# A change to a kernel

A Trainium2 kernel in raw Bass. Each change is traced through the code before it is run; then its result is given, and at the end why.

## The inputs

From the reference program:

~~~python
D_MODEL = 2048
BATCH = 1
SEQ = 256
DEPTH = 1
ATTN_HEAD_DIM = 128
ATTN_HEADS = D_MODEL // ATTN_HEAD_DIM
ATTN_WIDTH = ATTN_HEADS * ATTN_HEAD_DIM
MOBA_BLOCK = 256
MOBA_TOPK = 3
QUERY_CHUNK = 32
SSM_EXPAND = 2
SSM_INNER = SSM_EXPAND * D_MODEL
SSM_HEAD_DIM = 64
SSM_HEADS = SSM_INNER // SSM_HEAD_DIM
SSM_GROUPS = 8
SSM_STATE = 128
SSM_CONV = 4
SSM_CHUNK = 128
SSM_CONV_DIM = SSM_INNER + 2 * SSM_GROUPS * SSM_STATE
N_BRANCHES = 2
D_FF = 4 * D_MODEL
IN_SPLITS = (ATTN_WIDTH, ATTN_WIDTH, ATTN_WIDTH, SSM_INNER, SSM_CONV_DIM, SSM_HEADS, N_BRANCHES * D_MODEL)
IN_COLS = 3 * ATTN_WIDTH + SSM_INNER + SSM_CONV_DIM + SSM_HEADS + N_BRANCHES * D_MODEL
EPS = 1e-6
NEG_INF = -1e30
kernel_name = "hybrid_moba_ssd_gated_block"
_drawn_inputs = setup_inputs
def setup_inputs(seed: int = 0) -> dict:
    key = jax.random.key(seed)
    ks = jax.random.split(key, 18)
    f32 = jnp.float32
    def normal(k, shape, scale):
        return jax.random.normal(k, shape, f32) * scale
    x = normal(ks[0], (BATCH, SEQ, D_MODEL), 1.0)
    mix_norm_w = 1.0 + normal(ks[1], (DEPTH, D_MODEL), 0.02)
    w_in = normal(ks[2], (DEPTH, D_MODEL, IN_COLS), D_MODEL ** -0.5)
    q_norm_w = 1.0 + normal(ks[3], (DEPTH, ATTN_HEAD_DIM), 0.02)
    k_norm_w = 1.0 + normal(ks[4], (DEPTH, ATTN_HEAD_DIM), 0.02)
    conv_w = normal(ks[5], (DEPTH, SSM_CONV, SSM_CONV_DIM), SSM_CONV ** -0.5)
    conv_b = normal(ks[6], (DEPTH, SSM_CONV_DIM), 0.01)
    dt0 = jnp.exp(jax.random.uniform(ks[7], (DEPTH, SSM_HEADS), f32, math.log(1e-3), math.log(1e-1)))
    dt_bias = dt0 + jnp.log(-jnp.expm1(-dt0))
    a_log = jnp.log(jax.random.uniform(ks[8], (DEPTH, SSM_HEADS), f32, 1.0, 16.0))
    d_skip = 1.0 + normal(ks[9], (DEPTH, SSM_HEADS), 0.02)
    ssm_norm_w = 1.0 + normal(ks[10], (DEPTH, SSM_INNER), 0.02)
    w_attn_out = normal(ks[11], (DEPTH, ATTN_WIDTH, D_MODEL), ATTN_WIDTH ** -0.5)
    w_ssm_out = normal(ks[12], (DEPTH, SSM_INNER, D_MODEL), SSM_INNER ** -0.5)
    w_out = normal(ks[13], (DEPTH, D_MODEL, D_MODEL), D_MODEL ** -0.5)
    mlp_norm_w = 1.0 + normal(ks[14], (DEPTH, D_MODEL), 0.02)
    w_up = normal(ks[15], (DEPTH, D_MODEL, D_FF), D_MODEL ** -0.5)
    w_down = normal(ks[16], (DEPTH, D_FF, D_MODEL), D_FF ** -0.5)
    return {"x": x, "mix_norm_w": mix_norm_w, "w_in": w_in, "q_norm_w": q_norm_w, "k_norm_w": k_norm_w,
            "conv_w": conv_w, "conv_b": conv_b, "dt_bias": dt_bias, "a_log": a_log, "d_skip": d_skip,
            "ssm_norm_w": ssm_norm_w, "w_attn_out": w_attn_out, "w_ssm_out": w_ssm_out, "w_out": w_out,
            "mlp_norm_w": mlp_norm_w, "w_up": w_up, "w_down": w_down}
def setup_inputs(seed=0):
    import zlib
    import numpy as np
    out = dict(_drawn_inputs(seed))
    spreads = {}
    factors = {'mix_norm_w': 3.267,
     'q_norm_w': 8.0,
     'k_norm_w': 8.0,
     'conv_b': 7.886,
     'd_skip': 200.0,
     'ssm_norm_w': 16.128,
     'mlp_norm_w': 10.126}
    for name, (base, spread) in spreads.items():
        noise = np.random.default_rng([zlib.crc32(name.encode()), seed]).standard_normal(out[name].shape)
        drawn = base * np.exp(spread * noise) if base else spread * noise
        out[name] = __import__('jax').numpy.asarray(drawn.astype(out[name].dtype))
    for name, factor in factors.items():
        out[name] = (out[name] * factor).astype(out[name].dtype)
    return out
~~~

## The kernel

This version passes the check below. Parts that the changes do not touch are left out, as marked.

~~~python
import concourse.bass as bass
from concourse import mybir
from contextlib import ExitStack
D = 2048
T = 256
P = 128
NTOK = T // P
HD = 128
NH = D // HD
INNER = 2 * D
SHD = 64
SNH = INNER // SHD
# ... lines 13 to 22 left out
COLS = 512
KT = D // P
UK = 2
US = KT // UK
SLOTS = 4
LEAD = 3
XLEAD = 2
B_QKV = 0
# ... lines 31 to 36 left out
def build(nc, x, mix_norm_w, w_in, q_norm_w, k_norm_w, conv_w, conv_b, dt_bias, a_log, d_skip, ssm_norm_w,
# ... lines 38 to 47 left out
    with ctx:
        BASE = 16512
        KB = 1024
        at = {"RAW": 0, "HI": 16 * KB, "LO": 32 * KB, "A": 48 * KB, "B": 80 * KB, "C": 112 * KB, "D": 144 * KB,
              "E": 164 * KB, "W": 180 * KB}
        def sb(name, region, off, shape, dt=f32):
            return nc.alloc_sbuf_tensor_at(name, shape, dt, offset=BASE + at[region] + off)
        raw = [sb(f"raw{s}", "RAW", 4096 * s, [P, UK, COLS]) for s in range(SLOTS)]
        whi = [sb(f"whi{s}", "HI", 4096 * s, [P, UK, COLS], f32r) for s in range(SLOTS)]
        wlo = [sb(f"wlo{s}", "LO", 4096 * s, [P, UK, COLS], f32r) for s in range(SLOTS)]
        xT_hi = sb("xT_hi", "A", 0, [P, KT, T], f32r)
        xT_lo = sb("xT_lo", "A", 16 * KB, [P, KT, T], f32r)
        gT_hi = sb("gT_hi", "A", 0, [P, KT, T], f32r)
        gT_lo = sb("gT_lo", "A", 16 * KB, [P, KT, T], f32r)
        aT_hi = sb("aT_hi", "B", 0, [P, KT, T], f32r)
        aT_lo = sb("aT_lo", "B", 16 * KB, [P, KT, T], f32r)
        sT_lo = sb("sT_lo", "B", 0, [P, 2 * KT, T], f32r)
        hT_hi = sb("hT_hi", "B", 0, [P, KT, T], f32r)
        hT_lo = sb("hT_lo", "B", 16 * KB, [P, KT, T], f32r)
        q_st = sb("q_st", "C", 0, [P, NTOK, COLS])
        k_st = sb("k_st", "C", 4 * KB, [P, NTOK, COLS])
        v_st = sb("v_st", "C", 8 * KB, [P, NTOK, COLS])
        sq = sb("sq", "C", 12 * KB, [P, 8, HD])
        qT = sb("qT", "C", 16 * KB, [P, 4, T])
        kT = sb("kT", "C", 20 * KB, [P, 4, T])
        prob = sb("prob", "C", 24 * KB, [P, 3 * P])
        probT = sb("probT", "C", 24 * KB + 1536, [P, 3 * P])
        dist = sb("dist", "C", 24 * KB + 3072, [P, 3 * P])
        dist_i = sb("dist_i", "C", 24 * KB + 4608, [P, 3 * P], i32)
# ... lines 77 to 79 left out
        fT_lo = sb("fT_lo", "C", 16 * KB, [P, KT, T], f32r)
        dtw = sb("dtw", "D", 0, [P, KT, SNH])
        dtw_hl = sb("dtw_hl", "D", 4 * KB, [P, KT, 2 * SNH], f32r)
        prow = sb("prow", "D", 12 * KB, [P, 4, P])
        BT = sb("BT", "D", 0, [P, GROUPS, T])
        CT = sb("CT", "D", 8 * KB, [P, GROUPS, T])
        sgate = sb("sgate", "D", 0, [P, NTOK, D])
        x_in = sb("x_in", "E", 0, [P, NTOK, D])
        c_st = [sb(f"c_st{i}", "E", 4 * KB * i, [P, NTOK, COLS]) for i in range(2)]
        cacc = sb("cacc", "E", 8 * KB, [P, 4, T])
        cT = sb("cT", "E", 12 * KB, [P, 4, T])
        merged = sb("merged", "E", 0, [P, NTOK, D])
        h = sb("h", "E", 0, [P, NTOK, D])
        arow = sb("arow", "W", 8 * KB, [P, HG, P])
        M = sb("M", "W", 0, [P, HG, P])
        zs = sb("zs", "W", 4 * KB, [P, NTOK, COLS])
        xf = sb("xf", "W", 12 * KB, [P, HG, SHD])
        xd = sb("xd", "W", 14 * KB, [P, HG, SHD])
        yoff = sb("yoff", "W", 16 * KB, [P, HG, SHD])
        BTg = sb("BTg", "W", 18 * KB, [P, T])
        CTg = sb("CTg", "W", 19 * KB, [P, T])
        cb01 = sb("cb01", "W", 20 * KB, [P, P])
        cbm = sb("cbm", "W", 20 * KB + 512, [P, P])
# ... lines 103 to 108 stand in the diff
        woff = [21 * KB]
        def small(name, shape, dt=f32):
            n = 4
            for s in shape[1:]:
                n *= s
            t = sb(name, "W", woff[0], shape, dt)
            woff[0] += -(-n // 32) * 32
            return t
        ident = small("ident", [P, P])
        tri = small("tri", [P, P])
        strict = small("strict", [P, P])
        tri_mid = sb("tri_mid", "W", 13 * KB, [P, P])
# ... lines 121 to 137 left out
        acumT = sb("acumT", "W", 12 * KB, [P, T])
# ... lines 139 to 146 left out
        hss = small("hss", [P, NTOK, 4])
        hs2 = small("hs2", [P, 2])
        rstd2 = small("rstd2", [P, 2])
        assert BASE + at["W"] + woff[0] <= 229344, (woff[0], 229344 - BASE - at["W"])
        dts = [sb(f"dts{i}", "C", 12 * KB + 512 * i, [P, NTOK, SNH]) for i in range(8)]
        xjunk = [sb(f"xjunk{t}", "B", 8 * KB * t, [P, D]) for t in range(NTOK)]
        X_BANK = [6, 7, 4, 5, 2, 3, 6, 7]
        ps = [ctx.enter_context(nc.psum_tensor(f"ps{i}", [P, 512], f32)) for i in range(8)]
        SETS = [(ps[0], ps[1]), (ps[2], ps[3]), (ps[4], ps[5])]
        def sem(name):
            return ctx.enter_context(nc.semaphore(name))
        raw_in = [sem(f"raw_in{s}") for s in range(SLOTS)]
        half_in = sem("half_in")
        half_hi = sem("half_hi")
        half_lo = sem("half_lo")
        hi_ready = sem("hi_ready")
        lo_ready = sem("lo_ready")
        unit_used = sem("unit_used")
        set_free = [sem(f"set_free{k}") for k in range(3)]
        x_loaded = [sem(f"x_loaded{c}") for c in range(5)]
# ... lines 167 to 172 stand in the diff
        mix_T = sem("mix_T")
        mix_ready = sem("mix_ready")
        par_T = sem("par_T")
        par_ready = sem("par_ready")
        x_T = sem("x_T")
        xT_hi_done = sem("xT_hi_done")
        xT_lo_done = sem("xT_lo_done")
# ... lines 180 to 280 left out
        def _(sp):
            def load_block(b, w, row0, col0):
                for s in range(SLOTS if isinstance(b, int) and b == 0 else 0, US):
                    sp.wait_ge(lo_ready, US * b + s - SLOTS + 1)
# ... lines 285 to 288 left out
            for kk in range(UK):
                sp.dma_start(raw[0][:, kk, :], w_in[kk * P:(kk + 1) * P, Q0:Q0 + COLS]) \
                    .then_inc((half_in, raw_in[0])[kk], 16)
# ... lines 292 to 298 left out
            load_block(B_QKV, w_in, 0, Q0)
            load_block(B_QKV + 1, w_in, 0, K0)
            load_block(B_QKV + 2, w_in, 0, V0)
# ... lines 302 to 305 left out
            with sp.Fori(1, 4) as g:
                load_block(B_QKV + 3 * g, w_in, 0, Q0 + g * COLS)
                load_block(B_QKV + 3 * g + 1, w_in, 0, K0 + g * COLS)
                load_block(B_QKV + 3 * g + 2, w_in, 0, V0 + g * COLS)
# ... lines 310 to 355 left out
        def _(pe):
            mm = nc.tensor.matmul
            def transpose(dst, src):
                return nc.tensor.transpose(dst, src, ident[:, :])
            def first_unit(hi, lo):
# ... lines 361 to 374 stand in the diff
                    pe.wait_ge(set_free[k], uses)
                for s in range(from_unit, US):
                    if ready:
                        ready(s)
                    pe.wait_ge(hi_ready, US * b + s + 1)
                    pe.wait_ge(lo_ready, US * b + s + 1)
                    sl = s % SLOTS
                    for t in range(NTOK):
                        for kk in range(UK):
                            kt = kt0 + s * UK + kk
                            dst = SETS[k][t][:, :]
                            xh = hi[:, kt, t * P:(t + 1) * P]
                            xl = lo[:, kt, t * P:(t + 1) * P]
                            mm(dst, xh, whi[sl][:, kk, :], start=(s == 0 and kk == 0), stop=False)
                            mm(dst, xh, wlo[sl][:, kk, :], start=False, stop=False)
                            last = mm(dst, xl, whi[sl][:, kk, :], start=False, stop=(s == US - 1 and kk == UK - 1))
                        if first and t == 0 and s == US - 1:
                            last.then_inc(first, 1)
                    last.then_inc(unit_used, 1)
                    for f in (after or {}).get(s, ()):
# ... lines 395 to 403 stand in the diff
                def f():
                    pe.wait_ge(x_loaded[i if i < 2 else i // 2 + 1], 16)
                    if i >= 6:
                        pe.wait_ge(xT_lo_done, 2 * (i - 5))
                    for kk in range(2):
                        for t in range(NTOK):
                            kt = 2 * i + kk
                            last = transpose(ps[X_BANK[i]][:, kk * T + t * P:kk * T + (t + 1) * P],
                                             x_in[:, t, kt * P:(kt + 1) * P])
# ... lines 413 to 421 stand in the diff
                    if later(n):
                        pe.wait_ge(probT_ready, n)
                    transpose(ps[7][:, P:2 * P], prob[:, 0:P])
                    transpose(ps[7][:, 2 * P:3 * P], prob[:, P:2 * P])
                    transpose(ps[7][:, 0:P], prob[:, 2 * P:3 * P]).then_inc(p_T, 1)
                return f
            def at_pv(n, hh, g):
                def f():
# ... lines 430 to 433 left out
                    mm(ps[6][:, 0:T], v_st[:, 0, hh * HD:(hh + 1) * HD], probT[:, 0:T], start=True, stop=False)
                    mm(ps[6][:, P:T], v_st[:, 1, hh * HD:(hh + 1) * HD], probT[:, T:T + P], start=False,
# ... lines 436 to 448 left out
            def at_scores(n, hh):
                def f():
                    if later(n):
                        pe.wait_ge(aT_lo_done, n)
                    mm(ps[6][:, 0:T], qT[:, hh, P:T], kT[:, hh, :], start=True, stop=True)
                    mm(ps[6][:, T:T + P], qT[:, hh, 0:P], kT[:, hh, 0:P], start=True, stop=True).then_inc(scores, 1)
                return f
            def qk_transposes(g):
                def f():
                    for i, (st, (ba, bb)) in enumerate(((q_st, SETS[0]), (k_st, SETS[1]))):
                        pe.wait_ge(qk_normed, 2 * g + i + 1)
                        pe.wait_ge(set_free[i], g + 1)
                        for hh in range(4):
                            for t in range(NTOK):
                                o = (hh % 2) * T + t * P
                                last = transpose((ba, bb)[hh // 2][:, o:o + P], st[:, t, hh * HD:(hh + 1) * HD])
                        last.then_inc(qk_T, 1)
                return f
            def par_transposes():
                pe.wait_ge(par_loaded, 16 * 7)
                pe.wait_ge(xT_lo_done, 6)
                nc.tensor.transpose(ps[4][:, 0:CW_C - MLP_C], prow[0:CW_C - MLP_C, 0, :],
                                    ident[0:CW_C - MLP_C, 0:CW_C - MLP_C])
                for i in range(2):
                    last = nc.tensor.transpose(ps[4][:, 128 * (i + 1):128 * (i + 1) + 96], prow[0:96, 1 + i, :],
                                               ident[0:96, 0:96])
                last.then_inc(par_T, 1)
            def dt_matmuls():
                pe.wait_ge(dtw_hi_done, 1)
                pe.wait_ge(dtw_lo_done, 1)
                mm(ps[6][:, 0:T], dtw_hl[:, 0, :], xT_hi[:, 0, :], start=True, stop=False)
                for kt in range(KT):
                    mm(ps[6][0:SNH, 0:T], dtw_hl[:, kt, 0:SNH], xT_lo[:, kt, :], start=False, stop=False)
                for kt in range(1, KT):
                    last = mm(ps[6][:, 0:T], dtw_hl[:, kt, :], xT_hi[:, kt, :], start=False, stop=(kt == KT - 1))
                last.then_inc(dt_mm, 1)
            def dt_transposes():
                pe.wait_ge(dtT_ready, 1)
                for t in range(NTOK):
                    last = transpose(ps[7][:, t * P:(t + 1) * P], dtT[:, t * P:(t + 1) * P])
                last.then_inc(dt_back, 1)
            def decay_matmuls():
                pe.wait_ge(dt_ready, 1)
                pe.wait_ge(mid_ready, 1)
                mm(ps[6][:, 0:SNH], strict[:, :], la[:, 0, :], start=True, stop=True)
                mm(ps[6][:, SNH:2 * SNH], tri[:, :], la[:, 1, :], start=True, stop=True)
                for c in range(NTOK):
                    mm(ps[6][:, (c + 2) * SNH:(c + 3) * SNH], tri_mid[:, :], la[:, c, :], start=True, stop=True)
                for c in range(NTOK):
                    last = mm(ps[6][0:SNH, T + c * P:T + (c + 1) * P], la[:, c, :], tri_mid[:, :], start=True,
                              stop=True)
                last.then_inc(dec_mm, 1)
            pe.wait_ge(mix_ready, 1)
            first_unit(xT_hi, xT_lo)
            x_transposes(XLEAD)()
            a = {s: [x_transposes(XLEAD + s)] for s in range(1, US - XLEAD)}
            a[6] = [par_transposes]
            stream(B_QKV, 0, 0, xT_hi, xT_lo, ready=lambda s: pe.wait_ge(xT_lo_done, 2 * s + 2), after=a, from_unit=1)
            stream(B_QKV + 1, 1, 0, xT_hi, xT_lo, after={0: [dt_matmuls], 1: [dt_transposes]})
            pe.wait_ge(par_ready, 1)
            stream(B_QKV + 2, 2, 0, xT_hi, xT_lo, after={1: [decay_matmuls], 4: [qk_transposes(0)]})
            pe.wait_ge(dec_exp, 1)
            def qkv_group(g):
# ... lines 512 to 514 left out
                stream(B_QKV + 3 * g, 0, g, xT_hi, xT_lo, after=a[0])
# ... lines 516 to 521 left out
            def conv_T(m, i, staged, backs):
                def f():
# ... lines 524 to 530 left out
                    for c in range(4):
                        for t in range(NTOK):
                            o = (c % 2) * T + t * P
                            last = transpose(ps[4 + c // 2][:, o:o + P], c_st[i][:, t, c * P:(c + 1) * P])
                    last.then_inc(c_T, 1)
                return f
            def conv_back(m, src):
                def f():
                    pe.wait_ge(c_silu, m + 1)
                    for t in range(NTOK):
                        for c in range(4):
                            last = transpose(ps[4 + t][:, c * P:(c + 1) * P], src[:, c, t * P:(t + 1) * P])
                    last.then_inc(c_back, 1)
# ... lines 544 to 563 left out
                def f():
                    pe.wait_ge(xf_ready, n)
                    pe.wait_ge(cb01_ready, g + 1)
                    if later(g):
                        pe.wait_ge(yo_done, g)
                    mm(ps[7][:, :], cb01[:, :], xd[:, :, :].rearrange("p h d -> p (h d)"), start=True,
                       stop=True).then_inc(off_mm, 1)
                return f
            def ssd_y(n, c, g):
                def f():
# ... lines 574 to 577 left out
                    for hh in range(HG):
                        last = mm(ps[6][:, hh * SHD:(hh + 1) * SHD], M[:, hh, :], xf[:, hh, :], start=True,
                                  stop=True)
                    last.then_inc(y_mm, 1)
# ... lines 582 to 605 left out
            def y_transposes(G, i):
                def f():
                    pe.wait_ge(y_copied, G + 1)
                    for c in range(4):
                        for t in range(NTOK):
                            o = (c % 2) * T + t * P
                            last = transpose(ps[4 + 2 * i + c // 2][:, o:o + P], y_st[i][:, t, c * P:(c + 1) * P])
                    last.then_inc(y_T, 1)
                return f
            with pe.Fori(0, 2) as i:
                for k in range(2):
                    jb = 2 * i + k
                    G = 2 * jb
                    stream(B_GATE + jb, k, 18 + i, xT_hi, xT_lo,
                           after={2: [y_transposes(G, 0)], 6: [y_transposes(G + 1, 1)]})
            def m_transposes(j):
                def f():
# ... lines 623 to 625 left out
                    for c in range(4):
                        for t in range(NTOK):
                            o = (c % 2) * T + t * P
                            last = transpose(ps[4 + c // 2][:, o:o + P], m_st[:, t, c * P:(c + 1) * P])
                    last.then_inc(m_T, 1)
# ... lines 631 to 639 left out
            def h_transposes(j):
                def f():
# ... lines 642 to 647 left out
                    for c in range(4):
                        for t in range(NTOK):
                            o = (c % 2) * T + t * P
                            last = transpose(ps[ba + c // 2][:, o:o + P],
                                             h[:, t, j * COLS + c * P:j * COLS + (c + 1) * P])
                    last.then_inc(h_T, 1)
# ... lines 654 to 662 left out
            def r_transposes(q, u):
                def f():
# ... lines 665 to 669 left out
                    for c in range(4):
                        for t in range(NTOK):
                            o = (c % 2) * T + t * P
                            last = transpose(ps[ba + c // 2][:, o:o + P], r_st[:, t, c * P:(c + 1) * P])
                    last.then_inc(r_T, 1)
# ... lines 675 to 700 left out
        def _(act):
            A = nc.scalar.activation
            def split(b, s):
                if s >= US:
                    b, s = b + 1, s - US
                act.wait_ge(raw_in[s % SLOTS], 16 * ((US // SLOTS) * b + s // SLOTS + 1))
# ... lines 707 to 714 stand in the diff
                        f()
            def block_done(b):
                act.wait_ge(unit_used, US * b + US)
            for c in range(2):
# ... lines 719 to 721 left out
            act.wait_ge(const_ready, 1)
            act.wait_ge(const_ready, 1)
            A(gss[:, :], ident[:, 0:2], ACT.Copy)
            act.wait_ge(mix_T, 1)
# ... lines 726 to 741 stand in the diff
            for i in range(1, LEAD):
                split(0, i)
            def x_squares():
                for t in range(NTOK):
                    A(xjunk[t][:, :], x_in[:, t, :], ACT.Square, accum_out=xss[:, t:t + 1]).then_inc(xsq_done, 1)
            def dtw_round():
                act.wait_ge(dtw_loaded, 16)
                A(dtw_hl[:, :, 0:SNH], dtw[:, :, :], ACT.Copy).then_inc(dtw_hi_done, 1)
            def par_copy():
                act.wait_ge(par_T, 1)
                A(par[:, MLP_C:CW_C], ps[4][:, 0:CW_C - MLP_C], ACT.Copy)
                A(par[:, CW_C:CW_C + 96], ps[4][:, 128:224], ACT.Copy)
                A(par[:, CW_C + 96:NPAR], ps[4][:, 256:352], ACT.Copy).then_inc(par_ready, 1)
            def evac_qk(g, i, st):
                def f():
                    block_done(B_QKV + 3 * g + i)
# ... lines 758 to 761 left out
                    A(st[:, 0, :], SETS[i][0][:, :], ACT.Copy, scale=rstd1[:, 0:1])
                    A(st[:, 1, :], SETS[i][1][:, :], ACT.Copy, scale=rstd1[:, 1:2]).then_inc(set_free[i], 1)
                return f
            def evac_v(g):
                def f():
                    block_done(B_QKV + 3 * g + 2)
                    if later(g):
                        act.wait_ge(pv, 4 * g)
                    A(v_st[:, 0, :], SETS[2][0][:, :], ACT.Copy, scale=rstd1[:, 0:1])
                    A(v_st[:, 1, :], SETS[2][1][:, :], ACT.Copy, scale=rstd1[:, 1:2]).then_inc(set_free[2], 1)
                return f
            def evac_qkT(g):
                def f():
                    for i, (dst, w) in enumerate(((qT, QN_C), (kT, KN_C))):
# ... lines 776 to 779 left out
                        A(dst[:, 0:2, :], heads(SETS[i][0][:, :], 2), ACT.Copy, scale=par[:, w:w + 1])
                        A(dst[:, 2:4, :], heads(SETS[i][1][:, :], 2), ACT.Copy, scale=par[:, w:w + 1]) \
# ... lines 782 to 784 left out
                def f():
                    act.wait_ge(maxed, 2 * n + 2)
                    if later(n):
                        act.wait_ge(normed, 2 * n)
                    A(prob[:, 0:T], prob[:, 0:T], ACT.Exp, bias=negmax[:, 0:1], accum_out=psum_[:, 0:1])
                    A(prob[:, T:T + P], prob[:, T:T + P], ACT.Exp, bias=negmax[:, 1:2],
                      accum_out=psum_[:, 1:2]).then_inc(expd, 1)
                return f
            def at_copy(n):
                def f():
                    act.wait_ge(p_T, n + 1)
                    if later(n):
                        act.wait_ge(pv, n)
                    A(probT[:, :], ps[7][:, 0:3 * P], ACT.Copy).then_inc(probT_ready, 1)
                return f
            def at_hi(n):
                def f():
                    act.wait_ge(pv, n + 1)
                    A(aT_hi[:, bass.ds(n, 1), :].rearrange("p a t -> p (a t)"), ps[6][:, 0:T], ACT.Copy) \
                        .then_inc(aT_hi_done, 1)
# ... lines 805 to 814 left out
            def dt_chain():
                act.wait_ge(dt_back, 1)
                act.wait_ge(rstd1_ready, 1)
                for t in range(NTOK):
                    A(dts[0][:, t, :], ps[7][:, t * P:t * P + SNH], ACT.Copy, scale=rstd1[:, t:t + 1])
                    i = A(dts[6][:, t, :], ps[7][:, t * P + SNH:(t + 1) * P], ACT.Copy, scale=rstd1[:, t:t + 1])
# ... lines 821 to 827 left out
            def dtT_copy():
                act.wait_ge(dt_mm, 1)
                A(dtT[:, :], ps[6][:, 0:T], ACT.Copy).then_inc(dtT_ready, 1)
            def dec_chain():
                act.wait_ge(dec_mm, 1)
                A(acum[:, :, :].rearrange("p c h -> p (c h)"), ps[6][:, 2 * SNH:4 * SNH], ACT.Copy)
                A(acumT[0:SNH, :], ps[6][0:SNH, T:2 * T], ACT.Copy)
                A(dtd[:, :], ps[6][:, 0:SNH], ACT.Exp)
                A(eac[:, :], ps[6][:, SNH:2 * SNH], ACT.Exp).then_inc(dec_exp, 1)
# ... lines 837 to 847 stand in the diff
                a = attention(4 * g - 4)
                steps(B_QKV + 3 * g, add(a[0], 7, evac_qk(g, 0, q_st)))
                steps(B_QKV + 3 * g + 1, add(a[1], 7, evac_qk(g, 1, k_st)))
                a[2].setdefault(4, []).insert(0, evac_qkT(g))
                steps(B_QKV + 3 * g + 2, add(a[2], 7, evac_v(g)))
# ... lines 853 to 855 left out
            def conv_evac(m, k, i):
                def f():
                    block_done(B_CONV + m)
                    if not (isinstance(m, int) and m < 2):
                        act.wait_ge(c_T, m - 1)
                    A(c_st[i][:, 0, :], SETS[k][0][:, :], ACT.Copy, scale=rstd1[:, 0:1])
                    A(c_st[i][:, 1, :], SETS[k][1][:, :], ACT.Copy, scale=rstd1[:, 1:2]).then_inc(set_free[k], 1)
# ... lines 863 to 875 left out
            def conv_silu(m, dst):
                def f():
                    act.wait_ge(c_tap, 12 * m + 12)
                    A(dst, cacc[:, :, :], ACT.Silu).then_inc(c_silu, 1)
                return f
            def conv_out(m):
                def f():
                    g = m - 4
                    act.wait_ge(c_back, g + 1)
                    A(xs[:, bass.ds(g, 1), 0, :].rearrange("p a n -> p (a n)"), ps[4][:, :], ACT.Copy)
                    A(xs[:, bass.ds(g, 1), 1, :].rearrange("p a n -> p (a n)"), ps[5][:, :], ACT.Copy) \
                        .then_inc(c_out, 1)
                return f
            def conv_work(m, dst, kind, evac_f, more=None):
                d = dict(more or {})
                add(d, 1, conv_first(m))
                add(d, 4, conv_silu(m, dst))
# ... lines 893 to 908 left out
                def f():
                    act.wait_ge(seg_done, n + 1)
                    A(M[:, :, :], M[:, :, :], ACT.Exp).then_inc(dec_done, 1)
                return f
            def z_sigmoid(b, g):
                def f():
                    block_done(b)
                    if later(g):
                        act.wait_ge(yz_done, g)
                        act.wait_ge(ysq_done, 2 * g)
                    for t in range(NTOK):
                        A(zs[:, t, :], SETS[0][t][:, :], ACT.Sigmoid, scale=rstd1[:, t:t + 1]).then_inc(z_sig, 1)
                return f
            def agate(b, j):
                def f():
                    block_done(b)
                    for t in range(NTOK):
                        i = A(merged[:, t, bass.ds(j * COLS, COLS)], SETS[1][t][:, :], ACT.Sigmoid,
                              scale=rstd1[:, t:t + 1])
                    i.then_inc(set_free[1], 1)
                return f
            def y_squares(g):
                def f():
                    act.wait_ge(yz_done, g + 1)
                    if later(g):
                        act.wait_ge(yrs_done, g)
                    for t in range(NTOK):
                        A(zs[:, t, :], xs[:, bass.ds(g, 1), t, :].rearrange("p a n -> p (a n)"), ACT.Square,
                          accum_out=gss[:, t:t + 1]).then_inc(ysq_done, 1)
# ... lines 938 to 954 left out
                def f():
                    block_done(b)
                    for t in range(NTOK):
                        i = A(sgate[:, t, bass.ds(j * COLS, COLS)], SETS[k][t][:, :], ACT.Sigmoid,
                              scale=rstd1[:, t:t + 1])
                    i.then_inc(set_free[k], 1)
                return f
            def s_hi(G, i):
                def f():
                    act.wait_ge(y_T, G + 1)
                    for c in range(4):
                        A(sT_hi[:, bass.ds(4 * G + c, 1), :].rearrange("p a t -> p (a t)"),
                          ps[4 + 2 * i + c // 2][:, (c % 2) * T:(c % 2 + 1) * T], ACT.Copy,
                          scale=sw[i][:, c:c + 1]).then_inc(sT_hi_done, 1)
# ... lines 969 to 974 left out
            def half_evac(j):
                def f():
                    block_done(B_SSM + 2 * j)
                    if later(j):
                        act.wait_ge(m_step, 3 * j)
                    for t in range(NTOK):
                        i = A(s_half[:, t, :], SETS[0][t][:, :], ACT.Copy)
                    i.then_inc(set_free[0], 1)
                return f
            def g_hi(j):
                def f():
                    act.wait_ge(m_T, j + 1)
                    for i in range(2):
                        A(gT_hi[:, bass.ds(4 * j + 2 * i, 2), :], heads(ps[4 + i][:, :], 2), ACT.Copy) \
                            .then_inc(gT_hi_done, 1)
# ... lines 990 to 999 left out
                def f():
                    act.wait_ge(set_free[j % 2], 25 + j // 2)
                    act.wait_ge(h_sq, 2 * j)
                    for t in range(NTOK):
                        A(zs[:, t, :], h[:, t, j * COLS:(j + 1) * COLS], ACT.Square,
                          accum_out=hss[:, t, j:j + 1]).then_inc(h_sq, 1)
                return f
            def h_hi(j):
                def f():
                    act.wait_ge(h_T, j + 1)
                    ba = 6 if j % 2 == 0 else 4
                    for c in range(4):
                        kt = 4 * j + c
                        A(hT_hi[:, kt, :], ps[ba + c // 2][:, (c % 2) * T:(c % 2 + 1) * T], ACT.Copy,
                          scale=par[:, MLP_C + kt:MLP_C + kt + 1]).then_inc(hT_hi_done, 1)
# ... lines 1015 to 1018 left out
            def relu(b, k, n):
                def f():
# ... lines 1021 to 1025 left out
                    for t in range(NTOK):
                        i = A(r_st[:, t, :], SETS[k][t][:, :], ACT.Relu, scale=rstd2[:, t:t + 1])
                    i.then_inc(set_free[k], 1)
                return f
            def f_hi(n, u):
                def f():
                    act.wait_ge(r_T, n + 1)
                    for i in range(2):
                        A(fT_hi[:, 4 * u + 2 * i:4 * u + 2 * i + 2, :], heads(ps[4 + 2 * (u % 2) + i][:, :], 2),
                          ACT.Copy).then_inc(fT_hi_done, 1)
                return f
            def mlp(q, end=False):
# ... lines 1038 to 1046 left out
                for d in range(1, 4):
                    steps(b + 4 + d, last=end and d == 3)
# ... lines 1049 to 1055 left out
        def _(dve):
            V = nc.vector
            def split(b, s):
                if s >= US:
                    b, s = b + 1, s - US
# ... lines 1061 to 1087 stand in the diff
            for i in range(1, LEAD):
                split(0, i)
            def dtw_rest():
                dve.wait_ge(dtw_hi_done, 1)
                V.tensor_tensor(dtw_hl[:, :, SNH:2 * SNH], dtw[:, :, :], fp(dtw_hl[:, :, 0:SNH]), ALU.subtract) \
                    .then_inc(dtw_lo_done, 1)
            def x_mean():
# ... lines 1095 to 1147 left out
                def f():
                    n = 2 * g + i
                    dve.wait_ge(qk_rstd, n + 1)
                    v = st[:, :, :].rearrange("p t (h d) -> p (t h) d", d=HD)
                    V.tensor_tensor(v, v, over(rqk[:, :], 2, HD), ALU.mult).then_inc(qk_normed, 1)
# ... lines 1153 to 1172 left out
                def f():
                    dve.wait_ge(expd, n + 1)
                    V.reciprocal(pinv[:, :], psum_[:, :]).then_inc(inv_done, 1)
                    dve.wait_ge(inv_done, n + 1)
                    V.tensor_scalar(prob[:, 0:T], prob[:, 0:T], pinv[:, 0:1], None, ALU.mult).then_inc(normed, 1)
                    V.tensor_scalar(prob[:, T:T + P], prob[:, T:T + P], pinv[:, 1:2], None, ALU.mult) \
                        .then_inc(normed, 1)
                return f
            def at_lo(n):
                def f():
                    dve.wait_ge(aT_hi_done, n + 1)
                    V.tensor_tensor(aT_lo[:, bass.ds(n, 1), :].rearrange("p a t -> p (a t)"), ps[6][:, 0:T],
                                    fp(aT_hi[:, bass.ds(n, 1), :].rearrange("p a t -> p (a t)")),
                                    ALU.subtract).then_inc(aT_lo_done, 1)
# ... lines 1187 to 1193 left out
                    put(6 * hh, at_bias(n0 + hh, hh))
                    put(6 * hh + 1, at_norm(n0 + hh))
                    put(6 * hh + 4, at_lo(n0 + hh))
                return a
# ... lines 1198 to 1207 stand in the diff
                a = attention(4 * g - 4, g - 1)
                add(a[1], 1, qk_sums(g, 0))
                add(a[1], 3, qk_norm(g, 0, q_st))
                add(a[2], 1, qk_sums(g, 1))
                add(a[2], 3, qk_norm(g, 1, k_st))
                for i in range(3):
                    steps(B_QKV + 3 * g + i, a[i])
# ... lines 1215 to 1262 left out
                def f():
                    dve.wait_ge(cb_mm, n + 1)
                    V.tensor_tensor(cbm[:, :], ps[6][:, 0:P], tri[:, :], ALU.mult).then_inc(cbm_done, 1)
                    if c == 0:
                        if later(g):
                            dve.wait_ge(off_mm, g)
                        V.tensor_copy(cb01[:, :], ps[6][:, P:T]).then_inc(cb01_ready, 1)
                return f
            def ssd_M(n):
                def f():
                    dve.wait_ge(cbm_done, n + 1)
                    dve.wait_ge(dec_done, n + 1)
                    V.tensor_tensor(M[:, :, :], M[:, :, :], over(cbm[:, :], 1, HG), ALU.mult) \
                        .then_inc(M_ready, 1)
# ... lines 1277 to 1291 left out
            def z_gate(g):
                def f():
                    for t in range(NTOK):
                        dve.wait_ge(z_sig, 2 * g + 2)
                        i = V.scalar_tensor_tensor(zs[:, t, :], SETS[0][t][:, :], rstd1[:, t:t + 1], zs[:, t, :],
                                                   ALU.mult, ALU.mult)
                    i.then_inc(set_free[0], 1)
                return f
            def y_gated(g, k):
                def f():
                    dve.wait_ge(y_done, g + 1)
                    dve.wait_ge(set_free[0], 11 + g)
                    v = xs[:, bass.ds(g, 1), :, :].rearrange("p a t n -> p (a t) n")
                    V.tensor_tensor(v, v, zs[:, :, :], ALU.mult).then_inc(yz_done, 1)
# ... lines 1306 to 1318 left out
                def f():
                    block_done(b)
                    dve.wait_ge(set_free[1], 11 + 2 * j)
                    for t in range(NTOK):
                        v = merged[:, t, bass.ds(j * COLS, COLS)]
                        i = V.tensor_tensor(v, v, SETS[1][t][:, :], ALU.mult)
                    i.then_inc(set_free[1], 1)
# ... lines 1326 to 1374 left out
                def f():
                    for i in range(2):
                        dve.wait_ge(gT_hi_done, 2 * j + i + 1)
                        V.tensor_tensor(gT_lo[:, bass.ds(4 * j + 2 * i, 2), :], heads(ps[4 + i][:, :], 2),
                                        fp(gT_hi[:, bass.ds(4 * j + 2 * i, 2), :]), ALU.subtract) \
                            .then_inc(gT_lo_done, 1)
# ... lines 1381 to 1387 left out
                def f():
                    block_done(B_OUT + j)
                    dve.wait_ge(x_again, 16)
                    for t in range(NTOK):
                        v = h[:, t, j * COLS:(j + 1) * COLS]
                        i = V.tensor_tensor(v, v, SETS[j % 2][t][:, :], ALU.add)
                    i.then_inc(set_free[j % 2], 1)
                return f
            def h_lo(j):
                def f():
                    ba = 6 if j % 2 == 0 else 4
                    for half in range(2):
                        dve.wait_ge(hT_hi_done, 4 * j + 2 * half + 2)
                        for cc in range(2):
                            kt = 4 * j + 2 * half + cc
                            V.scalar_tensor_tensor(hT_lo[:, kt, :], ps[ba + half][:, cc * T:(cc + 1) * T],
                                                   par[:, MLP_C + kt:MLP_C + kt + 1], fp(hT_hi[:, kt, :]),
# ... lines 1405 to 1423 left out
            def h_down(q, d, last=False):
                def f():
                    if last:
                        dve.wait_ge(t0_used, 4)
                        v = h[:, 0, d * COLS:(d + 1) * COLS]
                        V.tensor_tensor(v, v, SETS[d % 2][0][:, :], ALU.add).then_inc(last_tile0, 1)
                        block_done(B_MLP + 8 * q + 4 + d)
                        v = h[:, 1, d * COLS:d * COLS + T]
                        V.tensor_tensor(v, v, SETS[d % 2][1][:, 0:T], ALU.add).then_inc(last_tile1, 1)
                        v = h[:, 1, d * COLS + T:(d + 1) * COLS]
                        V.tensor_tensor(v, v, SETS[d % 2][1][:, T:2 * T], ALU.add).then_inc(set_free[d % 2], 1)
                        return
                    block_done(B_MLP + 8 * q + 4 + d)
                    for t in range(NTOK):
                        v = h[:, t, d * COLS:(d + 1) * COLS]
                        i = V.tensor_tensor(v, v, SETS[d % 2][t][:, :], ALU.add)
                    i.then_inc(set_free[d % 2], 1)
                return f
            def mlp(q, end=False):
# ... lines 1443 to 1449 left out
                for d in range(1, 4):
                    steps(b + 4 + d, {7: [h_down(q, d, end and d == 3)]}, last=end and d == 3)
# ... lines 1452 to 1456 left out
        def _(pool):
            G = nc.gpsimd
            G.memset(ident[:, :], 0.0).then_inc(const_step, 1)
# ... lines 1460 to 1462 left out
            G.affine_select(out=ident[:, :], in_=ident[:, :], compare_op=ALU.not_equal, fill=1.0, base=0,
# ... lines 1464 to 1482 left out
            def load_params():
# ... lines 1484 to 1489 left out
                for i in range(2):
                    pool.dma_start(prow[0:96, 1 + i, :],
                                  conv_w[0, 2 * i:2 * i + 2, :].rearrange("k (a b) -> (k a) b", b=P)) \
# ... lines 1493 to 1499 stand in the diff
            pool.wait_ge(par_ready, 1)
            G.tensor_scalar(par[:, QN_C:QN_C + 1], par[:, QN_C:QN_C + 1], HD ** -0.5, None, ALU.mult) \
                .then_inc(const_ready, 1)
# ... lines 1503 to 1514 left out
            qk_work(0, 0, q_st)
            qk_work(0, 1, k_st)
            with pool.Fori(1, 4) as g:
                qk_work(g, 0, q_st)
# ... lines 1519 to 1604 left out
~~~

## The check

Each version is built for the chip and then run in the instruction-level simulator with its race detector on. The run must end, and the outputs must be finite and agree with the reference within bounds. A version can fail by a data race, a semaphore race, a deadlock, NaN or inf, wrong values, a read of memory that it has not written, or a refusal by the build. The simulator fills memory that was never written with NaN and refuses most reads of bytes that still belong to an earlier tile.

## Change 1, to the kernel above

~~~diff
--- before.py
+++ after.py
@@ -103,6 +103,7 @@
         dtT = sb("dtT", "W", 0, [P, T])
         la = sb("la", "W", 1 * KB, [P, NTOK, SNH])
         y_st = [sb(f"y_st{i}", "W", 4 * KB * i, [P, NTOK, GW]) for i in range(2)]
+        blank = sb("blank", "W", 4 * KB, [P, P])
         s_half = sb("s_half", "W", 0, [P, NTOK, COLS])
         m_st = sb("m_st", "W", 8 * KB, [P, NTOK, COLS])
         r_st = sb("r_st", "W", 0, [P, NTOK, COLS])
@@ -167,6 +168,7 @@
         par_loaded = sem("par_loaded")
         row_loaded = sem("row_loaded")
         dtw_loaded = sem("dtw_loaded")
+        blank_ready = sem("blank_ready")
         const_step = sem("const_step")
         const_ready = sem("const_ready")
         mix_loaded = sem("mix_loaded")
@@ -361,14 +363,13 @@
                 for kk in range(UK):
                     pe.wait_ge(xT_lo_done, kk + 1)
                     pe.wait_ge((half_hi, hi_ready)[kk], 1)
+                    for t in range(NTOK):
+                        mm(SETS[0][t][:, :], hi[:, kk, t * P:(t + 1) * P], whi[0][:, kk, :], start=(kk == 0), stop=False)
+                        mm(SETS[0][t][:, :], lo[:, kk, t * P:(t + 1) * P], whi[0][:, kk, :], start=False, stop=False)
                     pe.wait_ge((half_lo, lo_ready)[kk], 1)
                     for t in range(NTOK):
-                        dst = SETS[0][t][:, :]
-                        xh = hi[:, kk, t * P:(t + 1) * P]
-                        xl = lo[:, kk, t * P:(t + 1) * P]
-                        mm(dst, xh, whi[0][:, kk, :], start=(kk == 0), stop=False)
-                        mm(dst, xl, whi[0][:, kk, :], start=False, stop=False)
-                        last = mm(dst, xh, wlo[0][:, kk, :], start=False, stop=False)
+                        last = mm(SETS[0][t][:, :], hi[:, kk, t * P:(t + 1) * P], wlo[0][:, kk, :], start=False,
+                                  stop=False)
                 last.then_inc(unit_used, 1)
             def stream(b, k, uses, hi, lo, kt0=0, ready=None, after=None, first=None, from_unit=0):
                 if later(uses):
@@ -395,9 +396,10 @@
                         f()
             def keep_clock(n):
                 for _ in range(n):
-                    transpose(ps[1][:, 0:P], ident[:, :])
+                    mm(ps[1][:, 0:P], blank[:, :], blank[:, :], start=True, stop=True)
+            pe.wait_ge(blank_ready, 1)
+            keep_clock(4)
             pe.wait_ge(const_ready, 1)
-            keep_clock(8)
             pe.wait_ge(mix_loaded, 16)
             nc.tensor.transpose(ps[0][:, 0:KT], prow[0:KT, 3, :], ident[0:KT, 0:KT]).then_inc(mix_T, 1)
             def x_transposes(i):
@@ -413,9 +415,8 @@
                     last.then_inc(x_T, 1)
                 return f
             x_transposes(0)()
-            keep_clock(6)
+            keep_clock(2)
             x_transposes(1)()
-            keep_clock(4)
             def at_transpose(n):
                 def f():
                     pe.wait_ge(normed, 2 * n + 2)
@@ -707,8 +708,10 @@
                 if not (isinstance(b, int) and b == 0 and s < SLOTS):
                     act.wait_ge(unit_used, US * b + s - SLOTS + 1)
                 A(whi[s % SLOTS][:, :, :], raw[s % SLOTS][:, :, :], ACT.Copy).then_inc(hi_ready, 1)
-            def steps(b, work=None, last=False):
+            def steps(b, work=None, last=False, early=None):
                 for s in range(US):
+                    for f in (early or {}).get(s, ()):
+                        f()
                     if not (last and s + LEAD >= US):
                         split(b, s + LEAD)
                     for f in (work or {}).get(s, ()):
@@ -726,16 +729,17 @@
             A(par[:, 0:KT], ps[0][:, 0:KT], ACT.Copy).then_inc(mix_ready, 1)
             act.wait_ge(mix_ready, 1)
             def x_hi(i):
-                def f():
+                def f(kks=(0, 1)):
                     act.wait_ge(x_T, i + 1)
-                    for kk in range(2):
+                    for kk in kks:
                         kt = 2 * i + kk
                         A(xT_hi[:, kt, :], ps[X_BANK[i]][:, kk * T:(kk + 1) * T], ACT.Copy,
                           scale=par[:, MIX_C + kt:MIX_C + kt + 1]).then_inc(xT_hi_done, 1)
                 return f
-            x_hi(0)()
+            x_hi(0)((0,))
             act.wait_ge(half_in, 16)
             A(whi[0][:, 0, :], raw[0][:, 0, :], ACT.Copy).then_inc(half_hi, 1)
+            x_hi(0)((1,))
             act.wait_ge(raw_in[0], 16)
             A(whi[0][:, 1, :], raw[0][:, 1, :], ACT.Copy).then_inc(hi_ready, 1)
             x_hi(1)()
@@ -837,11 +841,8 @@
             def add(d, step, f):
                 d.setdefault(step, []).append(f)
                 return d
-            w = {s: [x_hi(XLEAD + s)] for s in range(US - XLEAD)}
-            w[5] = w[5] + [dtw_round]
-            w[6] = [x_squares]
-            w[7] = [par_copy, evac_qk(0, 0, q_st)]
-            steps(B_QKV, w)
+            w = {5: [dtw_round], 6: [x_squares], 7: [par_copy, evac_qk(0, 0, q_st)]}
+            steps(B_QKV, w, early={s: [x_hi(XLEAD + s)] for s in range(US - XLEAD)})
             steps(B_QKV + 1, {1: [dtT_copy], 2: [dt_chain], 7: [evac_qk(0, 1, k_st)]})
             steps(B_QKV + 2, {1: [dec_chain], 4: [evac_qkT(0)], 7: [evac_v(0)]})
             def qkv_group(g):
@@ -1061,27 +1062,31 @@
                 dve.wait_ge(hi_ready, US * b + s + 1)
                 V.tensor_tensor(wlo[s % SLOTS][:, :, :], raw[s % SLOTS][:, :, :], fp(whi[s % SLOTS][:, :, :]),
                                 ALU.subtract).then_inc(lo_ready, 1)
-            def steps(b, work=None, last=False):
+            def steps(b, work=None, last=False, early=None):
                 for s in range(US):
+                    for f in (early or {}).get(s, ()):
+                        f()
                     if not (last and s + LEAD >= US):
                         split(b, s + LEAD)
                     for f in (work or {}).get(s, ()):
                         f()
             def block_done(b):
                 dve.wait_ge(unit_used, US * b + US)
+            V.memset(blank[:, :], 0.0).then_inc(blank_ready, 1)
             dve.wait_ge(mix_ready, 1)
             def x_lo(i):
-                def f():
-                    dve.wait_ge(xT_hi_done, 2 * i + 2)
-                    for kk in range(2):
+                def f(kks=(0, 1)):
+                    for kk in kks:
                         kt = 2 * i + kk
+                        dve.wait_ge(xT_hi_done, kt + 1)
                         V.scalar_tensor_tensor(xT_lo[:, kt, :], ps[X_BANK[i]][:, kk * T:(kk + 1) * T],
                                                par[:, MIX_C + kt:MIX_C + kt + 1], fp(xT_hi[:, kt, :]), ALU.mult,
                                                ALU.subtract).then_inc(xT_lo_done, 1)
                 return f
-            x_lo(0)()
+            x_lo(0)((0,))
             dve.wait_ge(half_hi, 1)
             V.tensor_tensor(wlo[0][:, 0, :], raw[0][:, 0, :], fp(whi[0][:, 0, :]), ALU.subtract).then_inc(half_lo, 1)
+            x_lo(0)((1,))
             dve.wait_ge(hi_ready, 1)
             V.tensor_tensor(wlo[0][:, 1, :], raw[0][:, 1, :], fp(whi[0][:, 1, :]), ALU.subtract).then_inc(lo_ready, 1)
             x_lo(1)()
@@ -1198,10 +1203,7 @@
             def add(d, step, f):
                 d.setdefault(step, []).append(f)
                 return d
-            w = {s: [x_lo(XLEAD + s)] for s in range(US - XLEAD)}
-            w[5] = w[5] + [dtw_rest]
-            w[6] = [x_mean]
-            steps(B_QKV, w)
+            steps(B_QKV, {5: [dtw_rest], 6: [x_mean]}, early={s: [x_lo(XLEAD + s)] for s in range(US - XLEAD)})
             steps(B_QKV + 1, {2: [dt_chain], 4: [qk_sums(0, 0)], 5: [qk_norm(0, 0, q_st)]})
             steps(B_QKV + 2, {1: [qk_sums(0, 1)], 2: [dec_chain], 3: [qk_norm(0, 1, k_st)]})
             def qkv_group(g):
@@ -1493,7 +1495,7 @@
                         .then_inc(par_loaded, 16)
                 for w, dst in ((dt_bias, dbias), (a_log, alog), (d_skip, dskip)):
                     pool.dma_start(dst[:, :], w[0].partition_broadcast(P)).then_inc(row_loaded, 16)
-            pool.wait_ge(x_T, 2)
+            pool.wait_ge(x_T, 5)
             load_params()
             pool.wait_ge(xms_done, 1)
             G.tensor_tensor(rstd1[:, :], xss[:, :], neghalf[:, 0:2], ALU.pow).then_inc(rstd1_ready, 1)
~~~

### Trace

1. The hunks, in order.
 - `blank` is added at W + 4 KB, [P, P] f32: 512 bytes, W 4096 to 4608.
 - A semaphore `blank_ready` is added.
 - `first_unit` issues the `whi` products before waiting for the `wlo` half. It touches ps[0], ps[1], `half_hi`, `half_lo`, `hi_ready`, `lo_ready`.
 - `keep_clock` becomes a matmul of `blank` into ps[1][:, 0:P]. Four run before `const_ready`, two between `x_transposes(0)` and `(1)`, none after.
 - ACT `steps` gains `early`, run before `split`. `x_hi` gains `kks`, and `x_hi(0)` is cut in two around the first `whi` half.
 - DVE gets the same `early`, the memset of `blank`, and `x_lo` with `kks`. Its wait changes from `2 * i + 2` once to `kt + 1` per half.
 - Pool waits `x_T` 5 instead of 2 before `load_params`.

2. `blank`: is it written before it is read, and do its bytes collide? `V.memset(blank[:, :], 0.0).then_inc(blank_ready, 1)` precedes every DVE wait shown after it, and the PE has `pe.wait_ge(blank_ready, 1)` ahead of the first `keep_clock(4)`. The same bytes belong to `zs` (W 4 to 8 KB) and `y_st[1]`. `dtT` (0 to 1 KB) and `la` (1 to 1.5 KB) end below. The printed `zs` write in `z_sigmoid` follows `block_done(b)`, a wait on matmuls issued long after the six dummies. The Trainium skill states that matmuls start and complete in program order, so those reads are over. Some W declarations are left out; no printed early writer hits these bytes.

3. The dummy matmuls: both operands are f32 in SBUF, K = 128, 128 output columns within one bank. ps[1] is not read before `first_unit` overwrites all 512 columns with `start=(kk == 0)`. The mix transpose still follows `const_ready` and `mix_loaded`. This is legal and harmless.

4. `first_unit`, by hand. At kk = 0 it waits `xT_lo_done` 1 and `half_hi` 1, then for t = 0 and 1 issues hi·whi with start into ps[t] and lo·whi. Then it waits `half_lo` 1 and adds hi·wlo. At kk = 1 it waits `xT_lo_done` 2 and `hi_ready` 1, with no start, then `lo_ready` 1. Each bank gets one start, as its first real matmul. `last` is the kk = 1, t = 1 product with `wlo`, so `unit_used` becomes 1 after everything. ps[0] held the mix transpose, and `pe.wait_ge(mix_ready, 1)` stands before the call. The sum is complete.

5. Does the `early` order deadlock?
 - After `split(0, 1)` and `split(0, 2)`, ACT at s = 0 takes `x_hi(2)`, needing `x_T` 3. The PE gives that after unit 0, which needs only the first halves.
 - At s = 1, `x_hi(3)` needs `x_T` 4, after unit 1. Unit 1 needs `hi_ready` 2, `lo_ready` 2 and `xT_lo_done` 4, all from before the loop. Then `split(0, 4)` waits `unit_used` 1.
 - At s = 2, `x_hi(4)` needs unit 2, whose `hi_ready` 3 and `xT_lo_done` 6 exist.
 - At s = 5, `x_hi(7)` needs `x_T` 8, after unit 5. Unit 5 needs `hi_ready` 6, given by `split(0, 5)` at s = 2.
 No cycle. `x_transposes(6)` waits `xT_lo_done` 2 and `(7)` waits 4, so banks 6 and 7 have been drained.

6. Pool: `x_T` 5 arrives after unit 2. The parameters counted on `par_loaded` are first awaited by `par_transposes` after unit 6. Nothing printed that is needed for unit 2 comes from `load_params`. This wait only delays the DMAs.

7. The moved waits of `x_lo`: are the values read ready? For kt, `dve.wait_ge(xT_hi_done, kt + 1)` follows the ACT copy that increments to kt + 1, with increments in kt order on one engine. So `xT_hi[:, kt, :]` is complete and the values are right. The PSUM side remains to be asked: what did the old `2 * i + 2` exclude?

8. Both halves of pair i lie in one bank: `ps[X_BANK[i]][:, kk * T:(kk + 1) * T]`, 256 fp32 = 1 KiB each, all 128 partitions. Formerly DVE began on the bank only after ACT had read both halves. Now:
 - i = 2 (bank 4): ACT finishes columns 0:256 and `xT_hi_done` becomes 5. ACT goes straight to columns 256:512 of ps[4]. DVE, waiting for 5, starts reading columns 0:256 of ps[4].
 - i = 4 (bank 2): the same at 9.
 - i = 7 (bank 7): the same at 15.
 Nothing puts ACT's second read before or after DVE's first read. The only later wait, for 2i + 2, guards DVE's second half.

9. Are two reads of different columns a conflict? The Trainium skill says that ScalarE and VectorE on one bank and quadrant at once raise PSUM_COLLISION, reads against reads included and disjoint columns included, with wrong data for the readers. All four quadrants are shared here. The printed code elsewhere keeps whole banks apart: `h_lo` waits `4 * j + 2 * half + 2`, both columns groups of a bank, and `gT_lo` waits per whole bank.

10. How sure is the overlap? For i = 0, ACT has the `whi` half copy between its two reads, so timing may keep them apart, though no semaphore does. For i = 1, DVE is delayed by its `wlo` subtract and may overlap. For i from 2, once DVE has completed its preceding split, it sits at the wait and is released just as ACT moves to the second half; each read is 256 elements, so the two streams run together.

11. Weighing. Space, waits, accumulation flags and the `early` order all hold. The one fault is the loosened wait in `x_lo`: ACT and DVE on one PSUM bank, unordered, in all eight pairs and practically simultaneous from the third. The forecast is a failure as a PSUM bank conflict. The remaining doubt is whether the detector counts two reads.

Verdict before the run: it fails with a data race (chance of passing: 27 in 100).

### Result

The version failed with a data race.

~~~text
PsumBankConflict: PSUM bank conflict (core 0): DVE READ(ps6) and the earlier Activation READ(ps6) both use PSUM bank 6, partitions 0-31, and nothing orders them: the earlier instruction is Activation instruction #7 and engine DVE is only synchronized with Activation instructions through #5.
Prior Instruction I-8843 : ACT Activation wait:S[x_T]>=1 out=[dt.float32r@xT_hi_61_set+256:[[4096, 128], [1, 256]]] in=[dt.float32@ps6_set+256:[[512, 128], [1, 256]], 0, dt.float32@par_119_set+1:[[306, 128], [1, 1]], 0] func=ActivationFunctionType.Copy  update:S[xT_hi_done]++1
Current Instruction I-11889 : DVE TensorScalarPtr wait:S[xT_hi_done]>=1 out=[dt.float32r@xT_lo_62_set:[[4096, 128], [1, 256]]] in=[dt.float32@ps6_set:[[512, 128], [1, 256]], dt.float32@par_119_set:[[306, 128], [1, 1]], dt.float32@xT_hi_61_set:[[4096, 128], [1, 256]]] op0=AluOpType.mult reverse0=False op1=AluOpType.subtract reverse1=False apply_transpose=False is_tensor_scalar_addr=False is_scalar_tensor_tensor=True is_tensor_tensor_scan=False negate_second_output=False  update:S[xT_lo_done]++1
~~~

## Trying a fix

Steps 8 and 10 found it: Activation #7 is `x_hi(0)((1,))` on `ps6` columns 256:512; DVE's `x_lo(0)((0,))`, waiting `xT_hi_done` 1, knows Activation only through #5. Full pairs need `2 * i + 2` again; split pair 0 needs ACT to wait for DVE's first half.

~~~diff
--- before.py
+++ after.py
@@ -740,4 +740,5 @@
             act.wait_ge(half_in, 16)
             A(whi[0][:, 0, :], raw[0][:, 0, :], ACT.Copy).then_inc(half_hi, 1)
+            act.wait_ge(xT_lo_done, 1)
             x_hi(0)((1,))
             act.wait_ge(raw_in[0], 16)
@@ -1079,5 +1080,5 @@
                     for kk in kks:
                         kt = 2 * i + kk
-                        dve.wait_ge(xT_hi_done, kt + 1)
+                        dve.wait_ge(xT_hi_done, kt + 1 if len(kks) == 1 else 2 * i + 2)
                         V.scalar_tensor_tensor(xT_lo[:, kt, :], ps[X_BANK[i]][:, kk * T:(kk + 1) * T],
                                                par[:, MIX_C + kt:MIX_C + kt + 1], fp(xT_hi[:, kt, :]), ALU.mult,
~~~

Pair 0 now alternates ACT, DVE, ACT, DVE on bank 6, and pairs 1 to 7 give DVE the bank only after both ACT reads. The new ACT wait cannot close a cycle: `xT_lo_done` 1 needs only `xT_hi_done` 1, given earlier, and `half_hi` also precedes it. The main remaining risk is a fault the first one hid, such as `blank` meeting a W declaration in the left-out lines. Chance of passing: 88 in 100.

The patched version passed the check.

The run confirms the patched order without a chip run. It cures the fault: `act.wait_ge(xT_lo_done, 1)` puts ACT's second read of pair 0 after DVE's first, and pairs 1 to 7 get the full wait back. Pair 0's staging stays. Given up are the overlap of those two reads and DVE's per-half start in pairs 1 to 7. Separate banks for pair 0's halves would also serve. Neither hunk was tested alone.

## Why change 1 failed

The rule, from the Trainium skill's PSUM page, is that ScalarE and VectorE accesses to one bank and quadrant must be ordered, reads and disjoint columns included. In the passing kernel one wait for `2 * i + 2` held DVE until both ACT reads of the pair were done.

A chip would be harmed when the reads overlap: the skill gives PSUM_COLLISION, status 1004 and wrong reader data. Overlap in pair 0 is not shown, since the `whi` half copy lies between ACT's two reads. Later pairs have ACT's reads back to back.

The trace in hindsight. The forecast was right. Steps 8 and 9 decided it. Step 10 said of pair 0 that timing may keep the reads apart "though no semaphore does"; the report names exactly that pair, for lack of order. Its claim that from pair 2 "the two streams run together" is a timing guess that the result does not test. Step 5 is false in saying unit 0 "needs only the first halves": at kk = 1 `first_unit` waits `xT_lo_done` 2, `hi_ready` 1 and `lo_ready` 1. The conclusion of no cycle is unaffected. The result settles the doubt in step 11: the detector does count two reads. Step 2 rested partly on left-out W declarations; the patched version keeps `blank` where it was and passed.

To carry over. When a wait for both halves of a tile is loosened to one wait per half, check whether the halves share a PSUM bank and quadrants: ScalarE and VectorE accesses there, reads of disjoint columns included, still need an order, or separate banks or quadrants.
